# A change to a kernel

A Trainium2 kernel in Tile. Each change is traced through the code before it is run; then its result is given, and at the end why.

## The inputs

From the reference program:

~~~python
D_MODEL = 1024
BATCH = 1
SEQ = 512
DEPTH = 1
PLE_DIM = 256
D_FF = 2816
N_HEADS = 8
N_KV_HEADS = 2
HEAD_DIM = 64
HEADS_PER_GROUP = N_HEADS // N_KV_HEADS
NSA_WIDTH = N_HEADS * HEAD_DIM
KV_WIDTH = N_KV_HEADS * HEAD_DIM
S5_WIDTH = D_MODEL - NSA_WIDTH
S5_GROUP = 16
S5_GROUPS = S5_WIDTH // S5_GROUP
S5_STATE = 64
CMP_LEN = 32
CMP_STRIDE = 16
CMP_HIDDEN = 256
SEL_BLOCK = 64
SEL_TOPK = 16
WINDOW = 512
Q_BLOCK = 128
ROPE_THETA = 10000.0
RMS_EPS = 1e-6
NEG = -1e30
BIG = 1e9
IN_COLS = NSA_WIDTH + 6 * KV_WIDTH + 3 * N_HEADS + S5_WIDTH
kernel_name = "hybrid_nsa_s5_macaron_block"
~~~

The reference program's inputs, by name, type and shape:

~~~text
x: float32 [1, 512, 1024]
p: float32 [1, 1, 512, 256]
norm_ffn1: float32 [1, 1024]
ffn1_w1: float32 [1, 1024, 2816]
ffn1_w3: float32 [1, 1024, 2816]
ffn1_w2: float32 [1, 2816, 1024]
norm_mix: float32 [1, 1024]
w_in: float32 [1, 1024, 1816]
cmp_pe_k: float32 [1, 32, 64]
cmp_pe_v: float32 [1, 32, 64]
cmp_wk1: float32 [1, 2048, 256]
cmp_wk2: float32 [1, 256, 64]
cmp_wv1: float32 [1, 2048, 256]
cmp_wv2: float32 [1, 256, 64]
s5_a_re: float32 [1, 32, 64]
s5_a_im: float32 [1, 32, 64]
s5_log_dt: float32 [1, 32]
s5_b_re: float32 [1, 32, 64, 16]
s5_b_im: float32 [1, 32, 64, 16]
s5_c_re: float32 [1, 32, 16, 64]
s5_c_im: float32 [1, 32, 16, 64]
s5_d: float32 [1, 32, 16]
s5_w_glu: float32 [1, 512, 512]
s5_b_glu: float32 [1, 512]
w_out: float32 [1, 1024, 1024]
norm_ffn2: float32 [1, 1024]
ffn2_w1: float32 [1, 1024, 2816]
ffn2_w3: float32 [1, 1024, 2816]
ffn2_w2: float32 [1, 2816, 1024]
norm_ple: float32 [1, 1024]
w_ple_gate: float32 [1, 1024, 1024]
w_ple: float32 [1, 256, 1024]
norm_final: float32 [1024]
~~~

## The kernel

This version passes the check below. Parts that the changes do not touch are left out, as marked.

~~~python
import math
from contextlib import ExitStack
import numpy as np
import concourse.bass as bass
import concourse.tile as tile
from concourse import mybir
from concourse._compat import with_exitstack
F32 = mybir.dt.float32
FR = mybir.dt.float32r
BF = mybir.dt.bfloat16
I32 = mybir.dt.int32
AF = mybir.ActivationFunctionType
OP = mybir.AluOpType
AX = mybir.AxisListType
D_MODEL = 1024
SEQ = 512
PLE_DIM = 256
D_FF = 2816
KT = D_MODEL // 128
FT_N = D_FF // 128
CHUNKS = [range(0, 6), range(6, 12), range(12, 17), range(17, 22)]
UNIT = 1024
NEG = -1e30
MAGIC = 12582912.0
LOG2E = 1.4426950408889634
NG = 32
GC = 4
NCH = NG // GC
def _ffn_order():
    order = []
    for c, fl in enumerate(CHUNKS):
        order.append(("up", fl[0]))
        if c:
            order.append(("down", c - 1))
        order.extend(("up", f) for f in fl[1:])
    order.append(("down", len(CHUNKS) - 1))
    return order
FFN_ORDER = _ffn_order()
def _unit_widths():
    w = []
    def ffn():
        for kind, i in FFN_ORDER:
            w.extend([UNIT, UNIT] if kind == "up" else [UNIT] * len(CHUNKS[i]))
# ... lines 44 to 53 left out
UNIT_W = _unit_widths()
UNIT_OFF = np.concatenate([[0], np.cumsum(UNIT_W)]).tolist()
@with_exitstack
def block_kernel(ctx: ExitStack, tc: tile.TileContext, a: dict, out: bass.AP):
    nc = tc.nc
    V, S, G, PE = nc.vector, nc.scalar, nc.gpsimd, nc.tensor
    PS = bass.MemoryType.PSUM
    pers = ctx.enter_context(tc.tile_pool(name="pers", bufs=1))
    ring = ctx.enter_context(tc.tile_pool(name="ring", bufs=1))
    psum = ctx.enter_context(tc.tile_pool(name="psum", bufs=2, space=PS))
    dram = ctx.enter_context(tc.tile_pool(name="dram", bufs=1, space=bass.MemoryType.DRAM))
    def bank(tag, shape=(128, 512), dt=F32):
        return psum.tile(list(shape), dt, tag=tag, name="ps_" + tag)
    h = pers.tile([128, KT, SEQ], F32, name="h")
    xv = a["xT"].rearrange("(k p) t -> p k t", p=128)
    gains = pers.tile([128, 4, KT], F32, name="gains")
    nc.scalar.dma_start(gains, a["gains"])
    raws, loads = {}, {}
    def load_unit(i, q):
        w = UNIT_W[i]
        raw = ring.tile([128, UNIT], F32, tag="raw", name="raw", bufs=4)
        src = a["wpack"][128 * UNIT_OFF[i]:128 * UNIT_OFF[i + 1]].rearrange("(p c) -> p c", c=w)
        loads[i] = q.dma_start(raw[:, :w], src)
        raws[i] = raw
# ... lines 78 to 84 left out
    ident = pers.tile([128, 128], F32, name="ident")
    nc.gpsimd.dma_start(ident, a["ident"])
    identb = pers.tile([128, 128], BF, name="identb")
    G.tensor_copy(identb, ident)
    ones = pers.tile([128, 128], F32, name="ones")
    G.memset(ones, 1.0)
    def mm(o, lhsT, rhs, start, stop, **kw):
        PE.matmul(o, lhsT, rhs, start=start, stop=stop, **kw)
    unit_i = [0]
    def unit(raw_only=False, keep=None, sub=None):
        i = unit_i[0]
        unit_i[0] += 1
        w = UNIT_W[i]
        if i not in raws:
            load_unit(i, nc.scalar)
        raw = raws.pop(i)
        if raw_only:
            return raw
        pool, n = (keep, 5) if keep else (ring, 3)
        hi = pool.tile([128, UNIT], FR, tag="hi", name="hi", bufs=n)
        lo = pool.tile([128, UNIT], FR, tag="lo", name="lo", bufs=n)
        for c in ((slice(0, 512), slice(512, w)) if i == 0 else (slice(0, w),)):
            S.copy(hi[:, c], raw[:, c])
            (sub or V).tensor_tensor(lo[:, c], raw[:, c], hi[:, c].bitcast(F32), OP.subtract)
        return hi, lo
    def mm3(o, wh, wl, xh, xl, first, last):
        mm(o, wh, xh, first, False)
        mm(o, wh, xl, False, False)
        mm(o, wl, xh, False, last)
    xpool = ctx.enter_context(tc.tile_pool(name="xpool", bufs=1))
    npool = ctx.enter_context(tc.tile_pool(name="npool", bufs=1))
    class Norm:
        def __init__(self, gi, split=True):
            self.gi = gi
            self.split = split
            if split:
                self.xh = xpool.tile([128, KT, SEQ], FR, tag="xh", name="xh")
                self.xl = xpool.tile([128, KT, SEQ], FR, tag="xl", name="xl")
            self.acc = npool.tile([128, SEQ], F32, tag="acc", name="acc", bufs=1)
        def split_k(self, k):
            g = gains[:, self.gi, k:k + 1]
            S.activation(self.xh[:, k, :], h[:, k, :], AF.Copy, scale=g)
            V.scalar_tensor_tensor(self.xl[:, k, :], h[:, k, :], g, self.xh[:, k, :].bitcast(F32),
                                   OP.mult, OP.subtract)
        def square(self, k, adder):
            if k == 0:
                S.activation(self.acc, h[:, k, :], AF.Square)
            else:
                sq = npool.tile([128, SEQ], F32, tag="sq", name="sq", bufs=1)
                S.activation(sq, h[:, k, :], AF.Square)
                adder.tensor_tensor(self.acc, self.acc, sq, OP.add)
        def feed(self, k):
            if self.split:
                self.split_k(k)
            self.square(k, V)
        def finish(self):
            self.ri, pb = rsqrt_rows([self.acc], 4)
            self.rb = npool.tile([128, SEQ], F32, tag="rb", name="rb", bufs=1)
            V.tensor_copy(self.rb, pb)
    def rsqrt_rows(parts, nb):
# ... lines 145 to 148 left out
        ms, ri, t = (npool.tile([128, 4], F32, tag=n, name=n, bufs=2)[:, :nb] for n in ("ms", "ri", "nt"))
# ... lines 150 to 154 left out
        dg = npool.tile([128, 4, 128], F32, tag="dg", name="dg")[:, :nb]
# ... lines 156 to 160 left out
    def dump_h():
        for k in range(KT):
            nc.sync.dma_start(out.rearrange("(k p) t -> p k t", p=128)[:, k, :], h[:, k, :])
    negh = pers.tile([128, 4], F32, name="negh")
    G.memset(negh, -0.5)
    def ffn(nrm, done, bg=None, first=None):
        wait = next(bg) if bg else None
        with tc.tile_pool(name="ffn", bufs=2, reuse_waits="tile") as fp:
            hid = {}
            def up(f):
# ... lines 171 to 179 left out
                t1 = fp.tile([128, SEQ], F32, tag="t1", name="t1")
                V.tensor_tensor(t1, z[0], nrm.rb, OP.mult)
                S.activation(t1, t1, AF.Silu)
                t3 = fp.tile([128, SEQ], F32, tag="t3", name="t3")
                V.tensor_tensor(t3, z[1], nrm.rb, OP.mult)
                V.tensor_tensor(t3, t1, t3, OP.mult)
                hh = fp.tile([128, SEQ], FR, tag="hh", name="hh", bufs=8)
                hl = fp.tile([128, SEQ], FR, tag="hl", name="hl", bufs=8)
# ... lines 188 to 204 left out
            for kind, i in FFN_ORDER:
                if kind == "up":
                    up(i)
                    for _ in range(2):
                        if wait is not None and i >= wait:
                            wait = next(bg, None)
                else:
                    down(CHUNKS[i], i == len(CHUNKS) - 1)
    s5d = dram.tile([128, NG, 512], F32, tag="s5d", name="s5d")
    fd, md, gd, cd, sd = (s5d[:, :, i:j] for i, j in ((0, 128), (128, 256), (256, 384), (384, 448), (448, 512)))
    r8 = pers.tile([128, NG], F32, name="r8")
    def s5_constants(sp):
        yield 3
        if True:
            def t32(name, n=1):
                return sp.tile([128, n, NG], F32, name=name) if n > 1 else sp.tile([128, NG], F32, name=name)
            def late(dst, src):
                with tc.issue_after(loads[7].ins):
                    nc.scalar.dma_start(dst, src)
            prm = t32("prm", 3)
            late(prm, a["s5_prm"])
            bx = sp.tile([128, 2, NG, 16], F32, tag="bx", name="bx")
            late(bx, a["s5_b"])
            cx = sp.tile([128, 2, NG, 16], F32, name="cx")
            late(cx, a["s5_c"])
            dk = sp.tile([16, NG], F32, name="dk")
            late(dk, a["s5_dT"])
            sgn = sp.tile([128, 2], F32, name="sgn")
# ... lines 233 to 235 left out
            def exp(dst, src, w):
                xc, kk, f, p = (sp.tile([128, w], F32, tag=f"ex{i}", name=f"ex{i}") for i in range(4))
                ii = sp.tile([128, w], I32, tag="exi", name="exi")
# ... lines 239 to 250 left out
            PI = (3.140625, 9.67502593994140625e-4, 1.50995798977e-7)
            def reduce_pi(x, k, ph, mult):
                V.tensor_scalar(k, ph, 1.0 / (mult * math.pi), MAGIC, OP.mult, OP.add)
                V.tensor_scalar(k, k, -MAGIC, None, OP.add)
                src = ph
                for c in PI:
                    V.scalar_tensor_tensor(x, k, -c * mult, src, OP.mult, OP.add)
                    src = x
# ... lines 259 to 268 left out
            J = 9
# ... lines 270 to 329 left out
            b2 = sp.tile([128, 2, NG, 16], F32, name="b2")
            bt = sp.tile([128, NG, 16], F32, tag="bt", name="bt")
            def bc(t):
                return t[:, :, None].to_broadcast([128, NG, 16])
# ... lines 334 to 342 left out
            ft = sp.tile([128, NG, 8, 16], F32, tag="big0", name="ft")
# ... lines 344 to 349 left out
            fs = sp.tile([128, NG, 128], F32, tag="big1", name="fs")
# ... lines 351 to 358 left out
            gt = sp.tile([128, NG, 9, 16], F32, tag="big0", name="gt")
            cp = sp.tile([128, NG, 16], F32, name="cp")
            ct = sp.tile([128, NG, 16], F32, tag="bt", name="ct")
# ... lines 362 to 368 left out
            kt = sp.tile([16, NG, 128], F32, tag="big1", name="kt")
# ... lines 370 to 378 left out
            dd = sp.tile([16, NG, 16], F32, name="dd")
# ... lines 380 to 382 left out
            zz = sp.tile([128, NG, 112], F32, tag="big0", name="zz")
# ... lines 384 to 389 left out
            tcs = sp.tile([128, 2, NG, 64], F32, tag="big1", name="tcs")
            tc_, ts_ = tcs[:, 0], tcs[:, 1]
            w1 = sp.tile([128, NG, 32], F32, tag="bx", name="w1")
# ... lines 393 to 410 left out
    state = {}
    def feed_next(gi, split=True):
        def done(m):
            if m == 0:
                state["n"] = Norm(gi, split)
            state["n"].feed(m)
        return done
# ... lines 418 to 423 left out
    with tc.tile_pool(name="s5c", bufs=1, reuse_waits="tile") as sp:
# ... lines 425 to 432 left out
    ud = dram.tile([512, 8, 64], F32, tag="ud", name="ud")
    qd = dram.tile([64, 8, SEQ], F32, tag="qd", name="qd")
    kd = dram.tile([64, 4, SEQ], F32, tag="kd", name="kd")
    kcd = dram.tile([64, 2, SEQ], F32, tag="kcd", name="kcd")
    vcd = dram.tile([2, 64, SEQ], F32, tag="vcd", name="vcd")
    def mixer(ctx):
        mp = ctx.enter_context(tc.tile_pool(name="mix", bufs=1, reuse_waits="tile"))
        maskq = mp.tile([128, 128], BF, name="maskq")
        maskk = mp.tile([128, 128], BF, name="maskk")
        cmq = mp.tile([128, 4, 32], BF, name="cmq")
        cmk = mp.tile([32, SEQ], BF, name="cmk")
        for dst, n in ((maskq, "maskq"), (maskk, "maskk"), (cmq, "cmaskq"), (cmk, "cmaskk")):
            G.dma_start(dst, a[n])
        sel = mp.tile([48, 8], F32, name="sel")
        nc.scalar.dma_start(sel, a["sel"])
        orow = mp.tile([48, 3], F32, name="orow")
        nc.scalar.dma_start(orow, a["orow"])
        pe = mp.tile([128, 2, 16], F32, name="pe")
        nc.scalar.dma_start(pe, a["pe"])
        w2 = mp.tile([128, 2, 2, 64], F32, name="w2")
        nc.scalar.dma_start(w2, a["cmp_w2"])
        bglu = mp.tile([128, 4], F32, name="bglu")
        nc.scalar.dma_start(bglu, a["b_glu"])
        KA = mp.tile([128, 4, SEQ], FR, name="KA")
        KB = mp.tile([128, 4, SEQ], FR, name="KB")
        KAc = mp.tile([128, 2, 32], FR, name="KAc")
        KBc = mp.tile([128, 2, 32], FR, name="KBc")
        VL = mp.tile([128, 4, 4, 128], FR, name="VL")
        VLc = mp.tile([32, 2, 128], FR, name="VLc")
        gp1 = mp.tile([128, 4, 24], F32, name="gp1")
# ... lines 463 to 465 left out
        zero = mp.tile([128, 64], F32, name="zero")
        G.memset(zero, 0.0)
        tp = ctx.enter_context(tc.tile_pool(name="tmp", bufs=1, reuse_waits="tile"))
        s5x = ExitStack()
        s5w = s5x.enter_context(tc.tile_pool(name="s5w", bufs=2, reuse_waits="tile"))
# ... lines 471 to 474 left out
        def proj(tag="A"):
            wu = unit(sub=G)
            o = bank(tag)
            for k in range(KT):
                sl = slice(k * 128, (k + 1) * 128)
                mm3(o, wu[0][:, sl], wu[1][:, sl], nm.xh[:, k, :], nm.xl[:, k, :], k == 0, k == KT - 1)
            return o
        run = {"before": [], "now": []}
        def act(*args, **kw):
            with ExitStack() as order:
                for ins in run["before"]:
                    order.enter_context(tc.issue_after(ins.ins))
                run["now"].append(S.activation(*args, **kw))
        def new_run(table=None):
            run["before"], run["now"] = run["now"][-8:], []
            if table:
                run["before"] = [tc.keep_in_program_order(S.preload_act_table_set(table))]
        def s5_input():
            for m in range(4):
                o = proj("AD"[m % 2])
                ut = mp.tile([128, 8, 64], F32, tag="ut", name="ut", bufs=2)
# ... lines 496 to 498 left out
                if m % 2:
                    hf = m // 2
                    for s_ in range(8):
                        nc.sync.dma_start(u8[16 * s_:16 * s_ + 16, 16 * hf:16 * hf + 16],
                                          ud[256 * hf:256 * hf + 256, s_].rearrange("(g i) c -> i g c", i=16))
                yield
        cosr = mp.tile([128, SEQ], F32, name="cosr")
        sinr = mp.tile([128, SEQ], F32, name="sinr")
        ropes = []
        for i in range(2):
            raw = tp.tile([128, SEQ], F32, tag=f"r{i + 1}", name="rope")
            nc.gpsimd.dma_start(raw, a["rope"][:, i])
            ropes.append(raw)
        u8 = s5w.tile([128, NG, 64], F32, tag="u8", name="u8", bufs=1)
        def s5_in(j):
            sc = s5w.tile([128, GC, 512], F32, tag="sc", name="sc", bufs=3)
            G.dma_start(sc, s5d[:, GC * j:GC * j + GC])
            co, si = sc[:, :, 384:448], sc[:, :, 448:512]
            w = bank("D", (128, GC, 64))
            for g in range(GC):
                mm(w[:, g], sc[:, g, 0:128], u8[:, GC * j + g], True, True)
            t1, t2 = (s5w.tile([128, GC, 64], F32, tag=n, name=n) for n in ("t1", "t2"))
            V.tensor_tensor(t1, w, co, OP.mult)
# ... lines 522 to 524 left out
            vv = s5w.tile([128, GC, 64], F32, tag="vv", name="vv")
            for g in range(GC):
                V.tensor_tensor_scan(vv[:, g], r8[:, GC * j + g:GC * j + g + 1].to_broadcast([128, 64]), t1[:, g],
                                     0.0, OP.mult, OP.add)
            x1, x2 = (s5w.tile([128, GC, 64], F32, tag=n, name=n) for n in ("t1", "t2"))
            G.tensor_tensor(x2[64:128], vv[0:64], si[0:64], OP.mult)
            G.tensor_tensor(x2[0:64], vv[64:128], si[64:128], OP.mult)
            V.tensor_tensor(x1, vv, co, OP.mult)
            xx = s5w.tile([128, GC, 64], F32, tag="xx", name="xx")
            G.memset(xx[:, :, 0:1], 0.0)
            V.tensor_tensor(xx[:, :, 1:64], x1[:, :, 0:63], x2[:, :, 0:63], OP.add)
            return sc, xx
        def s5_out(j, yc, sc, xx):
            y = bank("D", (64, GC, 128))
            for g in range(GC):
                mm(y[:, g], u8[:, GC * j + g], sc[:, g, 128:256], True, False)
                mm(y[:, g], xx[:, g], sc[:, g, 256:384], False, True)
            half = slice(64 * (j % 2), 64 * (j % 2) + 64)
            S.copy(yc[:, :, half].rearrange("c t (g o) -> c g t o", o=16), y.rearrange("c g (t o) -> c g t o", o=16))
        def s5_back(m, yc):
            p = bank("D", (128, 8, 64))
            for t in range(8):
                PE.transpose(p[:, t], yc[:, t], ident[:64, :64])
            if m < 2:
                yt = mp.tile([128, SEQ], F32, tag="ut", name="yt", bufs=2)
            else:
                yt = npool.tile([128, SEQ], F32, tag=("sq", "dg")[m - 2], name="yt", bufs=1)
            S.copy(yt, p.rearrange("p t c -> p (t c)"))
            yts.append(yt)
        yts = []
        def s5_all():
            pend = s5_in(0)
            yield
            for j in range(NCH):
                nxt = s5_in(j + 1) if j + 1 < NCH else None
                yield
                if j % 2 == 0:
                    ysb = s5w.tile([64, 8, 128], F32, tag="ysb", name="ysb", bufs=1)
# ... lines 563 to 567 left out
        def rotary(dst, tag):
            oa = proj(tag)
            if not hasattr(nm, "rb"):
                nm.finish()
                for t, raw in zip((cosr, sinr), ropes):
                    V.tensor_tensor(t, raw, nm.rb, OP.mult)
            yield
            ob = proj(tag)
            a1, b1, a2, b2 = (tp.tile([128, SEQ], F32, tag=n, name=n) for n in ("r1", "rb1", "r2", "r3"))
            V.tensor_tensor(a1, oa, cosr, OP.mult)
            V.tensor_tensor(a2, oa, sinr, OP.mult)
            V.tensor_tensor(b1, ob, sinr, OP.mult)
            V.tensor_tensor(b2, ob, cosr, OP.mult)
            V.tensor_tensor(a1, a1, b1, OP.subtract)
            V.tensor_tensor(a2, a2, b2, OP.add)
            nc.sync.dma_start(dst[0:32].rearrange("r h t -> h r t"), a1)
            nc.sync.dma_start(dst[32:64].rearrange("r h t -> h r t"), a2)
            yield
        def kq():
            yield from rotary(kd, "A")
            for b in range(4):
                kf = mp.tile([128, SEQ], F32, tag="ra", name="kf", bufs=2)
                nc.sync.dma_start(kf[0:64], kd[:, b])
                nc.sync.dma_start(kf[64:128], kd[:, b])
                S.copy(KA[:, b], kf)
                V.tensor_tensor(KB[0:64, b], kf[0:64], KA[0:64, b].bitcast(F32), OP.subtract)
            yield from rotary(qd[:, 0:4], "B")
        def cmp_kv():
            o = proj()
            ta = mp.tile([128, SEQ], F32, tag="ra", name="ra", bufs=2)
            tb = tp.tile([128, SEQ], F32, tag="rb1", name="rb1")
            V.tensor_tensor(ta, o, cosr, OP.mult)
            V.tensor_tensor(tb[0:64], o[64:128], sinr[64:128], OP.mult)
            V.tensor_tensor(tb[64:128], o[0:64], sinr[0:64], OP.mult)
            V.tensor_tensor(ta[0:64], ta[0:64], tb[0:64], OP.subtract)
            V.tensor_tensor(ta[64:128], ta[64:128], tb[64:128], OP.add)
            for half in range(2):
                nc.sync.dma_start(kcd[32 * half:32 * half + 32].rearrange("r g t -> g r t"),
                                  ta[64 * half:64 * half + 64])
            yield
            o = proj()
            ta = mp.tile([128, SEQ], F32, tag="ra", name="ra", bufs=2)
            V.tensor_tensor(ta, o, nm.rb, OP.mult)
            nc.sync.dma_start(vcd.rearrange("g d t -> (g d) t"), ta)
            yield
        def v_gates():
            wv = [unit(sub=G) for _ in range(3)]
            for b in range(4):
                o = bank("A")
                ov = o[:, :280]
                for k in range(KT):
                    wt = wv[k // 3]
                    sl = slice((k % 3) * 280, (k % 3) * 280 + 280)
                    xs = slice(b * 128, (b + 1) * 128)
                    mm(ov, nm.xh[:, k, xs], wt[0][:, sl], k == 0, False)
                    mm(ov, nm.xh[:, k, xs], wt[1][:, sl], False, False)
                    mm(ov, nm.xl[:, k, xs], wt[0][:, sl], False, k == KT - 1)
                r1 = nm.ri[:, b:b + 1]
                pv = o[:, 0:256].rearrange("p (r d) -> p r d", r=4)
                S.activation(VL[:, b, :, 0:64], pv, AF.Copy, scale=r1)
                V.scalar_tensor_tensor(VL[:, b, :, 64:128], pv, r1, VL[:, b, :, 0:64].bitcast(F32),
                                       OP.mult, OP.subtract)
                V.tensor_scalar(gp1[:, b], o[:, 256:280], r1, -1.0, OP.mult, OP.mult)
                yield
            act(gp1, gp1, AF.Exp)
            V.tensor_scalar(gp1, gp1, 5e35, 1.0, OP.min, OP.add)
        def compress(src, i, pss):
            ev = []
            for g in range(2):
                st = tp.tile([128, SEQ], F32, tag=f"r{g + 1}", name="cst")
                nc.sync.dma_start(st[0:64], src[:, g])
                nc.sync.dma_start(st[64:128, 0:SEQ - 1], src[:, g, 1:SEQ])
                ev.append(st.rearrange("p (j l r) -> p l j r", l=8, r=2)[:, :, :, 0])
            sp = []
            for half in range(2):
                t = tp.tile([128, SEQ], F32, tag=("rb1", "r3")[half], name="cs")
                t = t.rearrange("p (l g j) -> p l g j", l=8, g=2)
                for g in range(2):
                    G.tensor_tensor(t[:, :, g], ev[g],
                                    pe[:, i, 8 * half:8 * half + 8, None].to_broadcast([128, 8, 32]), OP.add)
                sp.append(t)
            ps = bank("D", (63, 256))
            for q in range(4):
                raw = unit(True)
                for lq in range(4):
                    l = 4 * q + lq
                    lo = l // 8
                    xs = sp[lo][:, l % 8].rearrange("p g j -> p (g j)")[:, lo:lo + 63]
                    mm(ps, xs, raw[:, lq * 256:lq * 256 + 256], l == 0, l == 15)
                yield
            pss.append(ps)
        def cmp_all():
            hkv = npool.tile([128, SEQ], F32, tag="acc", name="chid", bufs=1)[:, :252]
            hk, hv = hkv.rearrange("p (i m c) -> i p m c", i=2, m=2)[0], hkv.rearrange("p (i m c) -> i p m c", i=2, m=2)[1]
            pss = []
            yield from compress(kcd, 0, pss)
            yield from compress(vcd.rearrange("g d t -> d g t"), 1, pss)
            for ps, hid in zip(pss, (hk, hv)):
                ht = mp.tile([128, SEQ], F32, tag="ra", name="ht", bufs=2)[:63, :256]
                act(ht, ps, AF.Gelu_apprx_tanh)
                pt = bank("C", (128, 2, 63))
                for m in range(2):
                    PE.transpose(pt[:, m], ht[:, m * 128:m * 128 + 128], ident[:63, :63])
                S.copy(hid, pt)
            p = bank("D", (64, 2, 32))
            for m in range(2):
                mm(p.rearrange("p g j -> p (g j)")[:, 0:63], w2[:, 0, m], hk[:, m], m == 0, m == 1)
            p = p[:, :, 0:31]
            S.copy(KAc[0:64, :, 0:31], p)
            S.copy(KAc[64:128, :, 0:31], p)
            V.tensor_tensor(KBc[0:64, :, 0:31], p, KAc[0:64, :, 0:31].bitcast(F32), OP.subtract)
            for g in range(2):
                p = bank("D", (31, 64))
                for m in range(2):
                    mm(p, hv[:, m, 32 * g:32 * g + 31], w2[:, 1, m], m == 0, m == 1)
                S.copy(VLc[0:31, g, 0:64], p)
                V.tensor_tensor(VLc[0:31, g, 64:128], p, VLc[0:31, g, 0:64].bitcast(F32), OP.subtract)
        def glu():
            for m in range(4):
                yt = yts[m]
                act(yt, yt, AF.Gelu_apprx_tanh)
                S.copy(oh[:, m], yt)
                V.tensor_tensor(ol[:, m], yt, oh[:, m].bitcast(F32), OP.subtract)
            yield
            for m in range(4):
                if m % 2 == 0:
                    wu = unit(sub=G)
                o = bank("A")
                for k in range(4):
                    q = (m * 4 + k) % 8
                    sl = slice(q * 128, (q + 1) * 128)
                    mm3(o, wu[0][:, sl], wu[1][:, sl], oh[:, k], ol[:, k], k == 0, k == 3)
                sg = mp.tile([128, 8, 64], F32, tag="ut", name="sg", bufs=2)
                act(sg.rearrange("p t c -> p (t c)"), o, AF.Sigmoid, bias=bglu[:, m:m + 1])
                yf = mp.tile([128, 8, 64], F32, tag="ra", name="yf", bufs=2)
                G.tensor_tensor(yf.rearrange("p t c -> p (t c)"), oh[:, m].bitcast(F32), ol[:, m].bitcast(F32), OP.add)
                V.tensor_tensor(sg, sg, yf, OP.mult)
                nat = sg.rearrange("p t c -> p c t")
                hv_ = oh[:, 4 + m].rearrange("p (c t) -> p c t", t=8)
                S.copy(hv_, nat)
                V.tensor_tensor(ol[:, 4 + m].rearrange("p (c t) -> p c t", t=8), nat, hv_.bitcast(F32), OP.subtract)
                yield
        def out_half(ks, done=None, sub=None):
            n = len(ks)
            for m in range(KT):
                o = bank("A")
                for j, k in enumerate(ks):
                    q = (m * n + j) % 8
                    if q == 0:
                        wu = unit(sub=sub)
                    sl = slice(q * 128, (q + 1) * 128)
                    mm3(o, wu[0][:, sl], wu[1][:, sl], oh[:, k], ol[:, k], j == 0, j == n - 1)
                V.tensor_tensor(h[:, m], h[:, m], o, OP.add)
                if done:
                    done(m)
                yield
        nmax = mp.tile([128, 4, 3, 8], F32, name="nmax")
        den = mp.tile([128, 4, 3, 8], F32, name="den")
        def scores(qb, env, pool):
            nk = (qb + 1) * 128
            tq = slice(qb * 128, (qb + 1) * 128)
            QA = pool.tile([128, 8, 128], FR, tag="QA", name="QA", bufs=2)
            QB = pool.tile([128, 8, 128], FR, tag="QB", name="QB", bufs=2)
            for hs in (slice(0, 4), slice(4, 8)):
                qf = mp.tile([128, 4, 128], F32, tag="ra", name="qf", bufs=2)
# ... lines 733 to 739 left out
            yield
            n = 4 // (qb + 1)
            for h0, br in [(h0, br) for half in range(2) for br in (1, 2) for h0 in range(4 * half, 4 * half + 4, n)]:
                if True:
                    hn = slice(h0, h0 + n)
                    s_ = bank("BC"[h0 // n % 2])[:, :n * nk].rearrange("p (h k) -> p h k", h=n)
                    for i in range(n):
                        kv = 2 * (br - 1) + (h0 + i) // 4
                        mm(s_[:, i], QA[:, h0 + i], KA[:, kv, :nk], True, False)
                        mm(s_[:, i], QB[0:64, h0 + i], KB[0:64, kv, :nk], False, False)
                        mm(s_[:, i, nk - 128:], identb, maskq, False, True)
                    mc = nmax[:, qb, br, hn]
                    dc = den[:, qb, br, hn]
                    V.tensor_reduce(mc, s_, AX.X, OP.max, negate=True)
                    for i in range(n):
                        act(s_[:, i], s_[:, i], AF.Exp, bias=mc[:, i:i + 1], accum_out=dc[:, i:i + 1])
                    yield
        def shifts():
            for qb in range(4):
                QA, QB = envs[qb]["QA"], envs[qb]["QB"]
                sc = bank("BC"[qb % 2], (128, 8, 32))
                for hd in range(8):
                    g = hd // 4
                    mm(sc[:, hd], QA[:, hd], KAc[:, g], True, False)
                    mm(sc[:, hd], QB[0:64, hd], KBc[0:64, g], False, False)
                    mm(sc[:, hd], identb, cmq[:, qb], False, True)
                mc = nmax[:, qb, 0]
                V.tensor_reduce(mc, sc, AX.X, OP.max, negate=True)
                V.tensor_scalar(mc, mc, 1e25, None, OP.min)
                ec = ap_.tile([128, 8, 32], F32, tag="ec", name="ec", bufs=2)
                V.tensor_tensor(ec, sc, mc[:, :, None].to_broadcast([128, 8, 32]), OP.add)
                act(ec, ec, AF.Exp)
                V.tensor_reduce(den[:, qb, 0], ec, AX.X, OP.add)
            V.tensor_scalar(den[:, :, 0], den[:, :, 0], 1e-30, None, OP.max)
            new_run()
            lw = mp.tile([128, SEQ], F32, tag="ra", name="lw", bufs=2)[:, :96]
            V.tensor_tensor(lw, den.rearrange("p q b h -> p (q b h)"), gp1.rearrange("p q c -> p (q c)"), OP.mult)
            act(lw, lw, AF.Ln)
            V.tensor_tensor(lw, nmax.rearrange("p q b h -> p (q b h)"), lw, OP.subtract)
            cc = mp.tile([128, SEQ], FR, tag="ra", name="cc", bufs=2)[:, :192].rearrange("p (q a c) -> p q a c", q=4, a=2)
            lw = lw.rearrange("p (q c) -> p q c", q=4)
            V.tensor_copy(cc[:, :, 0], lw)
            V.tensor_tensor(cc[:, :, 1], lw, cc[:, :, 0].bitcast(F32), OP.subtract)
            for qb in range(4):
                envs[qb]["cc"] = cc[:, qb].rearrange("p a b -> p (a b)")
        def values(qb, env):
            tq = slice(qb * 128, (qb + 1) * 128)
            QA, QB = env["QA"], env["QB"]
            ct = bank("D", (48, 128))
            PE.transpose(ct, env["cc"].bitcast(F32), ident)
            V.tensor_tensor(QB[64:112], ct[:, None, :].to_broadcast([48, 8, 128]),
                            sel[:, :, None].to_broadcast([48, 8, 128]), OP.mult)
            for g in range(2):
                hs = slice(4 * g, 4 * g + 4)
                qa = QA[:, hs].rearrange("p h q -> p (h q)")
                qbv = QB[0:112, hs].rearrange("p h q -> p (h q)")
                po = bank("D")
                blocks = [(0, 0)] + [(br, kb) for kb in range(qb + 1) for br in (1, 2)]
                for i, (br, kb) in enumerate(blocks):
                    st = bank("C")
                    if br == 0:
                        n = 32
                        mm(st[:n], KAc[:, g], qa, True, False)
                        mm(st[:n], KBc[0:112, g], qbv, False, False)
                        mm(st[:n], identb[:n, :n], cmk[:, None, tq].to_broadcast([n, 4, 128]), False, True)
                        vl = VLc[:, g]
                    else:
                        n = 128
                        kv = 2 * (br - 1) + g
                        ks = slice(kb * 128, (kb + 1) * 128)
                        mm(st, KA[:, kv, ks], qa, True, False)
                        mm(st, KB[0:112, kv, ks], qbv, False, kb < qb)
                        if kb == qb:
                            mm(st, identb, maskk[:, None, :].to_broadcast([128, 4, 128]), False, True)
                        vl = VL[:, kb, kv]
                    e = ap_.tile([128, 512], F32, tag="e", name="e", bufs=3)
                    eh = ap_.tile([128, 512], FR, tag="eh", name="eh", bufs=4)
                    act(e[:n], st[:n], AF.Exp)
                    V.tensor_copy(eh[:n], e[:n])
                    el = ap_.tile([128, 512], FR, tag="el", name="el", bufs=4)
                    (V if i % 2 else G).tensor_tensor(el[:n], e[:n], eh[:n].bitcast(F32), OP.subtract)
                    last = i == len(blocks) - 1
                    mm(po, vl, eh[:n], i == 0, False, skip_group_check=True)
                    mm(po[0:64], vl[:, 0:64], el[:n], False, last, skip_group_check=True)
                    yield
                t = ap_.tile([64, 2, 2, 128], F32, tag="pt", name="pt", bufs=1)
                S.copy(t.rearrange("p a b q -> p (a b q)"), po[64:128])
                o2 = ap_.tile([128, 2, 128], F32, tag="o2", name="o2")
                pv = po[0:64].rearrange("p (a b q) -> p a b q", a=2, b=2)
                for par in range(2):
                    V.tensor_tensor(o2[64 * par:64 * par + 64], pv[:, :, par], t[:, :, par], OP.add)
                S.copy(oh[:, 2 * g:2 * g + 2, tq], o2)
                V.tensor_tensor(ol[:, 2 * g:2 * g + 2, tq], o2, oh[:, 2 * g:2 * g + 2, tq].bitcast(F32), OP.subtract)
        def chain(*gs):
            for g in gs:
                yield from g
        def weave(*gens):
            n = max(c for _, c in gens)
            done = [0] * len(gens)
            for i in range(n):
                for j, (g, c) in enumerate(gens):
                    while done[j] * n < (i + 1) * c:
                        next(g, None)
                        done[j] += 1
        def drain(g):
            for _ in g:
                pass
        oh = xpool.tile([128, KT, SEQ], FR, tag="xh", name="oh")
        ol = xpool.tile([128, KT, SEQ], FR, tag="xl", name="ol")
        envs = {qb: {} for qb in range(4)}
        drain(kq())
        s5g, pg, cg, gg = s5_all(), chain(cmp_kv(), v_gates()), cmp_all(), glu()
        sg = chain(scores(3, envs[3], mp), scores(2, envs[2], mp))
        drain(s5_input())
        drain(rotary(qd[:, 4:8], "B"))
        new_run("exp_and_others")
        weave((s5g, 17), (sg, 34), (pg, 6))
        drain(s5g)
        drain(pg)
        drain(sg)
        s5x.close()
        ap_ = ctx.enter_context(tc.tile_pool(name="att", bufs=2, reuse_waits="tile"))
        s1, s0 = scores(1, envs[1], ap_), scores(0, envs[0], ap_)
        next(s1)
        next(s0)
        for _ in range(8):
            next(cg)
        new_run()
        next(gg)
        drain(cg)
        new_run()
        drain(gg)
        new_run("exp_and_others")
        fill = out_half(range(4, 8), sub=G)
        weave((chain(s1, s0), 12), (fill, 4))
        drain(s1)
        drain(s0)
        shifts()
        new_run("exp_and_others")
        vg = chain(*(values(qb, envs[qb]) for qb in (3, 2, 1, 0)))
        weave((vg, 48), (fill, 4))
        drain(vg)
        drain(fill)
        drain(out_half(range(4), feed_next(2)))
    with ExitStack() as mctx:
        mixer(mctx)
    if DEBUG_STOP == "mix":
        dump_h()
        return
    ffn(state["n"], feed_next(3))
    ng = state["n"]
    with tc.tile_pool(name="gate", bufs=2, reuse_waits="tile") as gp:
        pp = gp.tile([128, 2, SEQ], F32, tag="pp", name="pp", bufs=1)
        nc.scalar.dma_start(pp, a["pT"].rearrange("(k p) t -> p k t", p=128))
        ph = gp.tile([128, 2, SEQ], FR, tag="ph", name="ph", bufs=1)
        pl = gp.tile([128, 2, SEQ], FR, tag="pl", name="pl", bufs=1)
        S.copy(ph, pp)
        V.tensor_tensor(pl, pp, ph.bitcast(F32), OP.subtract)
        ple = gp.tile([128, KT, SEQ], F32, tag="ple", name="ple", bufs=1)
        for m in range(KT):
            if m % 4 == 0:
                wu = unit()
            o = bank("B")
            for k in range(2):
                q = (m * 2 + k) % 8
                sl = slice(q * 128, (q + 1) * 128)
                mm3(o, wu[0][:, sl], wu[1][:, sl], ph[:, k], pl[:, k], k == 0, k == 1)
            S.copy(ple[:, m], o)
        gf = gp.tile([128, KT], F32, tag="gf", name="gf", bufs=1)
        nc.scalar.dma_start(gf, a["gain_f"])
        acc = npool.tile([128, SEQ], F32, tag="acc", name="accf", bufs=1)
        ov = out.rearrange("(k p) t -> p k t", p=128)
        HS = SEQ // 2
        gate_w = []
        for hf in range(2):
            cs = slice(hf * HS, hf * HS + HS)
            for i in range(KT):
                m = i if hf == 0 else KT - 1 - i
                if hf == 0:
                    gate_w.append(unit(keep=gp if m < KT - 3 else None))
                wu = gate_w[m]
                o = bank("AB"[i % 2])[:, :HS]
                for k in range(KT):
                    sl = slice(k * 128, (k + 1) * 128)
                    mm3(o, wu[0][:, sl], wu[1][:, sl], ng.xh[:, k, cs], ng.xl[:, k, cs], k == 0, k == KT - 1)
                if i == 0 and hf == 0:
                    ng.finish()
                t = gp.tile([128, HS], F32, tag="gt", name="gt")
                V.tensor_tensor(t, o, ng.rb[:, cs], OP.mult)
                S.activation(t, t, AF.Sigmoid)
                V.tensor_tensor(t, t, ple[:, m, cs], OP.mult)
                V.tensor_tensor(h[:, m, cs], h[:, m, cs], t, OP.add)
                if i == 0:
                    S.activation(acc[:, cs], h[:, m, cs], AF.Square)
                else:
                    sq = gp.tile([128, HS], F32, tag="gsq", name="gsq")
                    S.activation(sq, h[:, m, cs], AF.Square)
                    if i < KT - 1:
                        V.tensor_tensor(acc[:, cs], acc[:, cs], sq, OP.add)
            _, pb = rsqrt_rows([acc[:, cs], sq], 2)
            for m in range(KT):
                V.scalar_tensor_tensor(ple[:, m, cs], h[:, m, cs], gf[:, m:m + 1], pb, OP.mult, OP.mult)
                if m % 2:
                    nc.sync.dma_start(ov[:, m - 1:m + 1, cs], ple[:, m - 1:m + 1, cs])
DEBUG_STOP = None
def _pack_weights(x):
    f32 = np.float32
    units = []
    def add(arr):
        units.append(np.ascontiguousarray(arr, dtype=f32).reshape(-1))
    def up_tile(w, f):
        add(w[:, f * 128:(f + 1) * 128].reshape(KT, 128, 128).transpose(1, 0, 2))
    def m_major(w, ms, ks):
        tiles = [w[k * 128:(k + 1) * 128, m * 128:(m + 1) * 128] for m in ms for k in ks]
        for i in range(0, len(tiles), 8):
            add(np.concatenate(tiles[i:i + 8], axis=1))
    def ffn(w1, w3, w2):
        for kind, i in FFN_ORDER:
            if kind == "up":
                up_tile(w1, i)
                up_tile(w3, i)
            else:
                m_major(w2, range(KT), CHUNKS[i])
    ffn(x["ffn1_w1"][0], x["ffn1_w3"][0], x["ffn1_w2"][0])
    w_in = x["w_in"][0]
    q = w_in[:, :512].reshape(D_MODEL, 8, 2, 32)
    kv = [w_in[:, 512 + 128 * i:640 + 128 * i] for i in range(6)]
    kc, vc, ks, vs, kw, vw = kv
    g = w_in[:, 1280:1304].reshape(D_MODEL, 8, 3).transpose(0, 2, 1).reshape(D_MODEL, 24)
    u = w_in[:, 1304:]
    kk = np.concatenate([ks, kw], axis=1).reshape(D_MODEL, 4, 2, 32)
    for half in range(2):
        up_tile(kk[:, :, half].reshape(D_MODEL, 128), 0)
    for pair in range(2):
        if pair:
            for m in range(4):
                up_tile(u, m)
        for half in range(2):
            up_tile(q[:, 4 * pair:4 * pair + 4, half].reshape(D_MODEL, 128), 0)
    up_tile(kc.reshape(D_MODEL, 2, 2, 32).transpose(0, 2, 1, 3).reshape(D_MODEL, 128), 0)
    up_tile(vc, 0)
    vt = np.concatenate([vs, vw, g], axis=1).reshape(KT, 128, 280).transpose(1, 0, 2)
    add(vt[:, 0:3])
    add(vt[:, 3:6])
    add(vt[:, 6:8])
    for w in (x["cmp_wk1"][0], x["cmp_wv1"][0]):
        w = w.reshape(16, 128, 256).transpose(1, 0, 2)
        for i in range(4):
            add(w[:, 4 * i:4 * i + 4])
    m_major(x["s5_w_glu"][0], range(4), range(4))
    m_major(x["w_out"][0], range(8), range(4, 8))
    m_major(x["w_out"][0], range(8), range(4))
    ffn(x["ffn2_w1"][0], x["ffn2_w3"][0], x["ffn2_w2"][0])
    m_major(x["w_ple"][0], range(8), range(2))
    m_major(x["w_ple_gate"][0], range(8), range(8))
    assert [len(t) // 128 for t in units] == UNIT_W
    return np.concatenate(units)
def _rope_tables():
    inv = np.float32(10000.0) ** (-np.arange(32, dtype=np.float32) / np.float32(32))
    ang = np.arange(SEQ, dtype=np.float32)[None, :] * inv.astype(np.float32)[:, None]
    t = np.stack([np.cos(ang.astype(np.float64)), np.sin(ang.astype(np.float64))], axis=1).astype(np.float32)
    return np.tile(t, (4, 1, 1))
def prep(x):
# ... lines 1003 to 1014 left out
    def dup(v):
        return np.concatenate([v, v], axis=0)
    re, im = x["s5_a_re"][0].T, x["s5_a_im"][0].T
    ldt = np.broadcast_to(x["s5_log_dt"][0][None, :], (64, NG))
    b_re, b_im = (x[n][0].transpose(1, 0, 2) for n in ("s5_b_re", "s5_b_im"))
    c_re, c_im = (x[n][0].transpose(2, 0, 1) for n in ("s5_c_re", "s5_c_im"))
    def pair(r, i):
        return c(np.stack([np.concatenate([r, i], axis=0), np.concatenate([i, r], axis=0)], axis=1))
    sg = np.ones((128, 2), f32)
    sg[:64, 0] = -1
    sg[64:, 1] = -1
    pe = np.stack([x["cmp_pe_k"][0].reshape(16, 128).T, x["cmp_pe_v"][0].reshape(16, 128).T], axis=1)
    w2 = np.stack([x["cmp_wk2"][0].reshape(2, 128, 64).transpose(1, 0, 2),
                   x["cmp_wv2"][0].reshape(2, 128, 64).transpose(1, 0, 2)], axis=1)
    return {
        "xT": c(x["x"][0].T),
        "pT": c(x["p"][0, 0].T),
        "wpack": _pack_weights(x),
        "gains": c(np.stack([x["norm_ffn1"][0], x["norm_mix"][0], x["norm_ffn2"][0], x["norm_ple"][0]])
                   .reshape(4, KT, 128).transpose(2, 0, 1)),
        "gain_f": c(x["norm_final"].reshape(KT, 128).T),
        "ident": np.eye(128, dtype=f32),
# ... lines 1037 to 1052 left out
def kernel(**inputs):
    import concourse.bacc as bacc
    from concourse.bass_utils import run_bass_kernel_spmd
    arrays = prep(inputs)
    nc = bacc.Bacc("TRN2", target_bir_lowering=False, num_devices=1)
    aps = {n: nc.dram_tensor("in_" + n, v.shape, mybir.dt.from_np(v.dtype), kind="ExternalInput").ap()
           for n, v in arrays.items()}
    out = nc.dram_tensor("out_0", (D_MODEL, SEQ), F32, kind="ExternalOutput").ap()
    with tile.TileContext(nc, schedule_with_timeline_sim=True) as tc:
        block_kernel(tc, aps, out)
    r = run_bass_kernel_spmd(nc, [{"in_" + n: v for n, v in arrays.items()}], core_ids=[0])
    return np.ascontiguousarray(r.results[0]["out_0"].T)[None]
~~~

## The check

Each version is built for the chip and then run in the instruction-level simulator with its race detector on. The run must end, and the outputs must be finite and agree with the reference within bounds. A version can fail by a data race, a semaphore race, a deadlock, NaN or inf, wrong values, a read of memory that it has not written, or a refusal by the build. The simulator fills memory that was never written with NaN and refuses most reads of bytes that still belong to an earlier tile. Tile gives a tile its slot at its first write; tiles of one tag take their slots in the order in which the code first writes them, while other ready work may be reordered; a deadlock over slots is found when the kernel is built.

## Change 1, to the kernel above

~~~diff
--- before.py
+++ after.py
@@ -535,12 +535,16 @@
             V.tensor_tensor(xx[:, :, 1:64], x1[:, :, 0:63], x2[:, :, 0:63], OP.add)
             return sc, xx
         def s5_out(j, yc, sc, xx):
-            y = bank("D", (64, GC, 128))
-            for g in range(GC):
-                mm(y[:, g], u8[:, GC * j + g], sc[:, g, 128:256], True, False)
-                mm(y[:, g], xx[:, g], sc[:, g, 256:384], False, True)
-            half = slice(64 * (j % 2), 64 * (j % 2) + 64)
-            S.copy(yc[:, :, half].rearrange("c t (g o) -> c g t o", o=16), y.rearrange("c g (t o) -> c g t o", o=16))
+            y = bank("D", (128, GC // 2, 128))
+            for i in range(GC // 2):
+                for lhs, cols, start in ((u8[:, GC * j:GC * j + GC], slice(128, 256), True),
+                                         (xx, slice(256, 384), False)):
+                    for p in range(2):
+                        g = 2 * i + p
+                        mm(y[64 * p:64 * p + 64, i], lhs[:, g], sc[:, g, cols], start, not start)
+            for p in range(2):
+                dst = yc[:, :, 64 * (j % 2):64 * (j % 2) + 64].rearrange("c t (i p o) -> p c i t o", p=2, o=16)[p]
+                S.copy(dst, y[64 * p:64 * p + 64].rearrange("c i (t o) -> c i t o", o=16))
         def s5_back(m, yc):
             p = bank("D", (128, 8, 64))
             for t in range(8):
@@ -631,7 +635,7 @@
                 yield
             act(gp1, gp1, AF.Exp)
             V.tensor_scalar(gp1, gp1, 5e35, 1.0, OP.min, OP.add)
-        def compress(src, i, pss):
+        def windows(src, i, tags):
             ev = []
             for g in range(2):
                 st = tp.tile([128, SEQ], F32, tag=f"r{g + 1}", name="cst")
@@ -639,36 +643,35 @@
                 nc.sync.dma_start(st[64:128, 0:SEQ - 1], src[:, g, 1:SEQ])
                 ev.append(st.rearrange("p (j l r) -> p l j r", l=8, r=2)[:, :, :, 0])
             sp = []
-            for half in range(2):
-                t = tp.tile([128, SEQ], F32, tag=("rb1", "r3")[half], name="cs")
+            for half, tag in enumerate(tags):
+                t = tp.tile([128, SEQ], F32, tag=tag, name="cs")
                 t = t.rearrange("p (l g j) -> p l g j", l=8, g=2)
                 for g in range(2):
                     G.tensor_tensor(t[:, :, g], ev[g],
                                     pe[:, i, 8 * half:8 * half + 8, None].to_broadcast([128, 8, 32]), OP.add)
                 sp.append(t)
-            ps = bank("D", (63, 256))
-            for q in range(4):
-                raw = unit(True)
-                for lq in range(4):
-                    l = 4 * q + lq
-                    lo = l // 8
-                    xs = sp[lo][:, l % 8].rearrange("p g j -> p (g j)")[:, lo:lo + 63]
-                    mm(ps, xs, raw[:, lq * 256:lq * 256 + 256], l == 0, l == 15)
-                yield
-            pss.append(ps)
+            return sp
         def cmp_all():
-            hkv = npool.tile([128, SEQ], F32, tag="acc", name="chid", bufs=1)[:, :252]
-            hk, hv = hkv.rearrange("p (i m c) -> i p m c", i=2, m=2)[0], hkv.rearrange("p (i m c) -> i p m c", i=2, m=2)[1]
-            pss = []
-            yield from compress(kcd, 0, pss)
-            yield from compress(vcd.rearrange("g d t -> d g t"), 1, pss)
-            for ps, hid in zip(pss, (hk, hv)):
-                ht = mp.tile([128, SEQ], F32, tag="ra", name="ht", bufs=2)[:63, :256]
-                act(ht, ps, AF.Gelu_apprx_tanh)
-                pt = bank("C", (128, 2, 63))
-                for m in range(2):
-                    PE.transpose(pt[:, m], ht[:, m * 128:m * 128 + 128], ident[:63, :63])
-                S.copy(hid, pt)
+            sps = windows(kcd, 0, ("rb1", "r3")), windows(vcd.rearrange("g d t -> d g t"), 1, ("rb1", "r3"))
+            ps = bank("D", (128, 256))
+            for l in range(16):
+                if l % 2 == 0:
+                    raw = unit(True)
+                lo, n = l // 8, 64 - l // 8
+                for i in range(2):
+                    xs = sps[i][lo][:, l % 8].rearrange("p g j -> p (g j)")[:, lo:64]
+                    w = (2 * i + l % 2) * 256
+                    mm(ps[64 * i:64 * i + n], xs, raw[:, w:w + 256], l == 0, l == 15)
+                if l % 2:
+                    yield
+            ht = mp.tile([128, SEQ], F32, tag="ra", name="ht", bufs=2)[:, :256]
+            act(ht, ps, AF.Gelu_apprx_tanh)
+            pt = bank("C", (128, 2, 128))
+            for m in range(2):
+                PE.transpose(pt[:, m], ht[:, m * 128:m * 128 + 128], ident)
+            hid = npool.tile([128, SEQ], F32, tag="acc", name="chid", bufs=1)[:, :256].rearrange("p (m c) -> p m c", m=2)
+            S.copy(hid, pt)
+            hk, hv = hid[:, :, 0:63], hid[:, :, 64:127]
             p = bank("D", (64, 2, 32))
             for m in range(2):
                 mm(p.rearrange("p g j -> p (g j)")[:, 0:63], w2[:, 0, m], hk[:, m], m == 0, m == 1)
@@ -754,8 +757,8 @@
                     for i in range(n):
                         act(s_[:, i], s_[:, i], AF.Exp, bias=mc[:, i:i + 1], accum_out=dc[:, i:i + 1])
                     yield
-        def shifts():
-            for qb in range(4):
+        def compressed(*qbs):
+            for qb in qbs:
                 QA, QB = envs[qb]["QA"], envs[qb]["QB"]
                 sc = bank("BC"[qb % 2], (128, 8, 32))
                 for hd in range(8):
@@ -770,6 +773,8 @@
                 V.tensor_tensor(ec, sc, mc[:, :, None].to_broadcast([128, 8, 32]), OP.add)
                 act(ec, ec, AF.Exp)
                 V.tensor_reduce(den[:, qb, 0], ec, AX.X, OP.add)
+                yield
+        def shifts():
             V.tensor_scalar(den[:, :, 0], den[:, :, 0], 1e-30, None, OP.max)
             new_run()
             lw = mp.tile([128, SEQ], F32, tag="ra", name="lw", bufs=2)[:, :96]
@@ -871,13 +876,13 @@
         drain(gg)
         new_run("exp_and_others")
         fill = out_half(range(4, 8), sub=G)
-        weave((chain(s1, s0), 12), (fill, 4))
-        drain(s1)
-        drain(s0)
+        sg = chain(compressed(3, 2), s1, compressed(1), s0, compressed(0))
+        weave((sg, 16), (fill, FILL))
+        drain(sg)
         shifts()
         new_run("exp_and_others")
         vg = chain(*(values(qb, envs[qb]) for qb in (3, 2, 1, 0)))
-        weave((vg, 48), (fill, 4))
+        weave((vg, 48), (fill, 8 - FILL))
         drain(vg)
         drain(fill)
         drain(out_half(range(4), feed_next(2)))
@@ -941,6 +946,7 @@
                 V.scalar_tensor_tensor(ple[:, m, cs], h[:, m, cs], gf[:, m:m + 1], pb, OP.mult, OP.mult)
                 if m % 2:
                     nc.sync.dma_start(ov[:, m - 1:m + 1, cs], ple[:, m - 1:m + 1, cs])
+FILL = 4
 DEBUG_STOP = None
 def _pack_weights(x):
     f32 = np.float32
@@ -982,10 +988,9 @@
     add(vt[:, 0:3])
     add(vt[:, 3:6])
     add(vt[:, 6:8])
-    for w in (x["cmp_wk1"][0], x["cmp_wv1"][0]):
-        w = w.reshape(16, 128, 256).transpose(1, 0, 2)
-        for i in range(4):
-            add(w[:, 4 * i:4 * i + 4])
+    wk, wv = (x[n][0].reshape(16, 128, 256).transpose(1, 0, 2) for n in ("cmp_wk1", "cmp_wv1"))
+    for i in range(8):
+        add(np.concatenate([wk[:, 2 * i:2 * i + 2], wv[:, 2 * i:2 * i + 2]], axis=1))
     m_major(x["s5_w_glu"][0], range(4), range(4))
     m_major(x["w_out"][0], range(8), range(4, 8))
     m_major(x["w_out"][0], range(8), range(4))
~~~

### Trace

1. The diff, hunk by hunk.
- `s5_out`: `y` in PSUM tag "D" becomes (128, 2, 128); groups land on partitions `64 * p`; two `S.copy` into `yc` (tag "ysb").
- `compress` becomes `windows(src, i, tags)`: staging tiles in pool `tp` with tags "r1", "r2", window tiles with the passed tags; no matmuls inside.
- `cmp_all`: calls `windows` twice, both with `("rb1", "r3")`; one `ps` (128, 256) in tag "D"; `ht` ("ra"), `pt` ("C", 128×2×128), `hid` ("acc"); `hk`, `hv` are column slices.
- `shifts` is split: the per-`qb` loop becomes generator `compressed` (PSUM "B"/"C", tag "ec", `nmax`, `den`).
- Schedule: `compressed` is chained with `s1`, `s0`; weave counts 16, `FILL`, `8 - FILL`.
- `FILL = 4` at module level.
- `_pack_weights`: eight units, each two K slices and two V slices.

2. Slots of "rb1" and "r3". The pool is `tp = ctx.enter_context(tc.tile_pool(name="tmp", bufs=1, reuse_waits="tile"))`, and `t = tp.tile([128, SEQ], F32, tag=tag, name="cs")` passes no `bufs`. Each tag has one slot. A tile keeps its slot until all its accessors are done. The new line `sps = windows(kcd, 0, ("rb1", "r3")), windows(vcd..., 1, ("rb1", "r3"))` creates four tiles, first written in this order:
- K0 = `sps[0][0]`, tag "rb1"
- K1 = `sps[0][1]`, tag "r3"
- V0 = `sps[1][0]`, tag "rb1"
- V1 = `sps[1][1]`, tag "r3"

V0's first GpSimd write needs K0 released, and V1's needs K1 released. In the passing code the K matmuls ran to l = 15 inside `compress` before the V tiles were traced. That line `mm(ps, xs, raw[...])` has moved out, so the question is whether K0 can be released without V0 existing.

3. The matmul loop by hand, with unit U0 the first of the eight.
- l = 0: `raw` = U0, lo = 0, n = 64. i = 0 reads K0[:, 0], w = 0, writes `ps[0:64]`, start. i = 1 reads V0[:, 0], w = 512, writes `ps[64:128]`, start.
- l = 1: U0. i = 0 reads K0[:, 1], w = 256; i = 1 reads V0[:, 1], w = 768.
- l = 7: U3. i = 0 is the last reader of K0.
- l = 8: U4, lo = 1, n = 63. i = 0 reads K1, i = 1 reads V1.
- l = 15: U7. i = 0 is the last reader of K1.

As traced, matmul (0, i=1) needs V0, V0 needs K0's release, and that needs matmul (7, i=0), which stands later in the code. The Trainium skill, "TensorE: Matmul & The Clock Gate", states that MATMULs start and end in strict queue order. If they are queued as written, or if Tile chains the writes to the one tile `ps`, (0, 1) blocks (1, 0) and K0 is never released.

4. Can reordering break the cycle? Suppose the scheduler treats `ps[0:64]` and `ps[64:128]` as independent and runs all i = 0 matmuls ahead. The weights then decide. `raw = ring.tile([128, UNIT], F32, tag="raw", name="raw", bufs=4)` gives four slots, and each unit now holds K and V columns, so a unit is released only after its i = 1 matmuls.
- K matmuls l = 0..7 need U0..U3: four tiles, four slots. This fits if no other "raw" tile has to be live at that moment.
- After (7, 0), K0 is released, V0 is written, (0..7, 1) run and U0..U3 are released.
- K matmuls l = 8..15 need U4..U7, again four slots. After (15, 0), K1 is released and V1 is written.

So the weight ring does not by itself close the escape: it fits exactly. Step 3's cycle therefore depends on whether writes to `ps` stay in order.

5. Order of writes to `ps`. In the passing code K and V each had a tile of its own; now `ps = bank("D", (128, 256))` is one tile, 1 KiB per partition, inside one bank, and all 32 matmuls write it. Tile derives write-after-write dependencies from a tile's access history, tracks overlap in PSUM per bank within a tensor, and gives two TensorE instructions on the same bank queue order. Both halves sit in the same bank, so (1, 0) is ordered after (0, 1). The cycle is then closed:
- (0, 1) waits for the GpSimd write of V0;
- that write waits for the "rb1" slot held by K0;
- K0's release waits for (1, 0) … (7, 0);
- (1, 0) is ordered behind (0, 1).

The escape of step 4 exists only if that tracking separates partitions 0..63 from 64..127.

6. Accumulation in `ps`, should it run. The Trainium skill, "PSUM — Partial Sum Buffer", states that a first matmul clears the written-bits only on the quadrants it writes, and that groups in different quadrants of a bank are independent. K uses quadrants 0–1, V uses 2–3. At l = 0, n = 64 writes all 128 partitions, so `act(ht, ps, ...)` reads written bytes. Partitions 63 and 127 hold only l = 0..7 sums; after the transpose they are columns 63 and 127, excluded by `hid[:, :, 0:63]` and `hid[:, :, 64:127]`. For lo = 1, `[:, 1:64]` has 63 columns, equal to n.

7. Packing. A unit is [wk 2i, wk 2i+1, wv 2i, wv 2i+1], 4 × 256 = 1024 columns; `w = (2 * i + l % 2) * 256` gives 0, 256, 512, 768 in that order. The count stays eight, and `l % 2` yields eight times for `range(8)` of `next(cg)`. The widths in `_unit_widths` are left out.

8. `s5_out`. For i = 0: start p = 0 (g = 0), start p = 1 (g = 1), then both accumulate; both groups close before i = 1 starts and clears bits, leaving data intact. Outputs start at partitions 0 and 64. `dst` column is i·32 + p·16 + o = 16·g + o with g = 2i + p, the old layout. `S.copy` for p = 1 reads partitions 64..127 and writes 0..63; each operand takes its partitions from its own dim 0. The two copies cover all 64 columns of the half.

9. `compressed` and the weave. Yields: 2 + 8 (`s1`, n = 2) + 1 + 4 (`s0`, n = 4) + 1 = 16. `KAc`, `KBc` are written in `drain(cg)` earlier; `envs[*]["QA"]` are set by the first `next` of each `scores` (lines partly left out). `shifts()` follows `drain(sg)`, so `den[:, :, 0]` is complete. `FILL` is a module global, defined before the kernel is traced.

10. Forecast. Steps 6 to 9 close. The fault met first is the slot cycle of steps 3 and 5: V0 and K0 share the single "rb1" slot while their readers alternate in one PSUM bank, and V1 and K1 repeat it on "r3". It should be reported as a deadlock when the kernel is built. A pass would need the halves of `ps` scheduled apart with the "raw" ring exactly full, which is possible but unlikely.

Verdict before the run: it deadlocks (chance of passing: 12 in 100).

### Result

The version deadlocked.

~~~text
DeadlockException: Deadlock detected!
Tile raw_4219 (needed by I-4220, InstDMACopy from kernel.py::76) is waiting for a slot of tag 'raw' (without tag= or offset=, a tile's tag is its name) of pool 'ring' (bufs=4); all of that tag's slots are held by raw_4195, raw_4201, raw_4207, raw_4213.
Tile cs_4188 (needed by I-4189, InstTensorTensor from kernel.py::650) is waiting for a slot of tag 'rb1' of pool 'tmp' (bufs=1); all of that tag's slots are held by cs_4176.
Tile cs_4191 (needed by I-4192, InstTensorTensor from kernel.py::650) is waiting for a slot of tag 'r3' of pool 'tmp' (bufs=1); all of that tag's slots are held by cs_4179.
If the tiles on a line above must be live at the same time, raise bufs= for their tag or give some of them another tag.
  line 1066, in kernel: with tile.TileContext(nc, schedule_with_timeline_sim=True) as tc:
~~~

## Trying a fix

Steps 3 and 5 found it. On "rb1", cs_4188 is V0, blocked by K0, cs_4176; on "r3", cs_4191 is V1, blocked by K1, cs_4179. The four raws held, raw_4195 to raw_4213, are U0 to U3; raw_4219 is U4. V0 and V1 need other slots.

~~~diff
--- before.py
+++ after.py
@@ -636,5 +636,5 @@
             act(gp1, gp1, AF.Exp)
             V.tensor_scalar(gp1, gp1, 5e35, 1.0, OP.min, OP.add)
-        def windows(src, i, tags):
+        def windows(src, i, pool, tags, bufs):
             ev = []
             for g in range(2):
@@ -645,5 +645,5 @@
             sp = []
             for half, tag in enumerate(tags):
-                t = tp.tile([128, SEQ], F32, tag=tag, name="cs")
+                t = pool.tile([128, SEQ], F32, tag=tag, name="cs", bufs=bufs)
                 t = t.rearrange("p (l g j) -> p l g j", l=8, g=2)
                 for g in range(2):
@@ -653,5 +653,6 @@
             return sp
         def cmp_all():
-            sps = windows(kcd, 0, ("rb1", "r3")), windows(vcd.rearrange("g d t -> d g t"), 1, ("rb1", "r3"))
+            sps = (windows(kcd, 0, tp, ("rb1", "r3"), 1),
+                   windows(vcd.rearrange("g d t -> d g t"), 1, mp, ("ra", "ra"), 2))
             ps = bank("D", (128, 256))
             for l in range(16):
~~~

All four windows can now be live together. The two "ra" slots of mp have the same 2 KiB size and are already reserved, so no space is added. Earlier "ra" tiles likely end before the windows, and ht comes only after the last matmul. U0 to U3 then drain before U4. The remaining risk is a fault hidden behind the deadlock, chiefly the final matmuls closing 63 partitions of groups opened on 64. Chance of passing: 82 in 100.

The patched version passed the check.

The run confirms that separate slots for V0 and V1 let the build finish, and the simulator met no fault in the parts that steps 6 to 9 describe; it was not run on a chip. The patch cures the fault and keeps the whole change. It adds a wait: the V windows now wait for earlier "ra" tiles, the `qf` tiles among them. Their last readers stand partly in left-out lines, so that part of the forecast was a guess.

## Why change 1 failed

The rule that decides the case is that a tile keeps its slot until its last reader has run; the check text gives the slot at first write, and the message shows the slots still held.

Before the change, `compress` traced all 16 K matmuls, into a `ps` of their own, before the V tiles were written. Every reader of the K windows therefore stood ahead of the V windows, and one slot per tag was enough.

On a chip. The build stops while the instructions are being ordered, so no program exists and nothing reaches a chip.

The trace in hindsight. Steps 2, 3 and 5 decided it and hold. The doubt of step 4 is settled: the escape was not taken. Step 5 rested on a description of per-bank tracking; the result fits it, but the message names no such edge. Steps 7 and 9 leaned on left-out lines of `_unit_widths` and `scores`.

To carry over. When two sequential phases that reuse the same tags are merged into one interleaved loop, list each tile's first write and last reader, count how many tiles per tag must now be live together, and compare that with the tag's `bufs`.
